# A change to a kernel

A Trainium2 kernel in raw Bass. Each change is traced through the code before it is run; then its result is given, and at the end why.

## The inputs

From the reference program:

~~~python
D_MODEL = 2048
BATCH = 1
SEQ = 512
DEPTH = 1
DEC_BATCH = 1
DEC_SEQ = 32
PAST_LEN = 512
CHUNK = 64
MIX_WIDTH = D_MODEL
A_DK = 64
A_DV = 2 * A_DK
A_HEADS = (MIX_WIDTH // 2) // A_DV
B_DH = 64
B_HEADS = (MIX_WIDTH // 2) // B_DH
B_KV_HEADS = B_HEADS // 4
B_GROUP = B_HEADS // B_KV_HEADS
WINDOW = 128
WINDOW_CHUNKS = WINDOW // CHUNK
D_FF = ((11 * D_MODEL // 4) + 127) // 128 * 128
CONV_W = 3
Q_BLOCK = 128
EPS = 1e-6
NEG = -1e30
A_QW = A_HEADS * 2 * A_DK
A_KW = A_HEADS * 2 * A_DK
A_VW = A_HEADS * A_DV
B_QW = B_HEADS * B_DH
B_KW = B_KV_HEADS * B_DH
B_VW = B_KV_HEADS * B_DH
IN_WIDTH = A_QW + A_KW + A_VW + B_QW + B_KW + B_VW
IN_SPLITS = [A_QW, A_QW + A_KW, A_QW + A_KW + A_VW, A_QW + A_KW + A_VW + B_QW,
             A_QW + A_KW + A_VW + B_QW + B_KW]
kernel_name = 'hybrid_diffattn_sinkswa_convffn_stream'
~~~

The reference program's inputs, by name, type and shape:

~~~text
x_prompt: float32 [1, 512, 2048]
x_sample: float32 [1, 32, 2048]
cache_a_k: float32 [1, 1, 512, 8, 128]
cache_a_v: float32 [1, 1, 512, 8, 128]
cache_b_k: float32 [1, 1, 128, 4, 64]
cache_b_v: float32 [1, 1, 128, 4, 64]
state_conv: float32 [1, 1, 2, 11264]
c_prompt: float32 [1, 2048]
c_sample: float32 [1, 2048]
w_mod: float32 [1, 2048, 12288]
b_mod: float32 [1, 12288]
g_attn: float32 [1, 2048]
w_in: float32 [1, 2048, 4608]
lambda_q1: float32 [1, 64]
lambda_k1: float32 [1, 64]
lambda_q2: float32 [1, 64]
lambda_k2: float32 [1, 64]
subln_g: float32 [1, 128]
sinks: float32 [1, 16]
w_out: float32 [1, 2048, 2048]
g_ffn: float32 [1, 2048]
w_up: float32 [1, 2048, 11264]
conv_w: float32 [1, 3, 11264]
conv_b: float32 [1, 11264]
w_down: float32 [1, 5632, 2048]
g_final: float32 [2048]
~~~

## The kernel

This version passes the check below. Parts that the changes do not touch are left out, as marked.

~~~python
from contextlib import ExitStack
import concourse.bass as bass
from concourse import mybir
F32 = mybir.dt.float32
F32R = mybir.dt.float32r
ALU = mybir.AluOpType
ACT = mybir.ActivationFunctionType
P = 128
D = 2048
KT = D // P
TP, TS = 512, 32
T = TP + TS
QT = TP // P
H0 = T // 2
HALF = [(0, H0), (H0, T - H0)]
PIECES = [[(0, H0, 0)], [(H0, TP - H0, 0), (TP, TS, 1)]]
BLK = 8
CW = BLK * P
NR = 4
NW = 4
PAST = 512
CHUNK = 64
A_HEADS, A_DK, A_DV = 8, 64, 128
# ... lines 24 to 26 left out
DFF = 5632
FT = DFF // P
GRP = 4
# ... lines 30 to 33 left out
LOWEST = -3.0e38
ZSLABS = 36
ZH = 2 * ZSLABS
OH = 2 * KT
# ... lines 38 to 44 stand in the diff
EG = 512
EGT = EG // P
E_GROUPS = MOD_EARLY // EGT
EK = CW // EG
EPG = KT // EK
EC = E_GROUPS * EPG
# ... lines 51 to 62 left out
TURNS = [(h, i) for h in range(A_HEADS) for i in range(6)]
# ... lines 64 to 72 left out
    for u, first in ((0, 54), (1, 56), (2, 58), (4, 66), (5, 68), (6, 70)):
# ... lines 74 to 80 left out
    for hf in range(ZH):
# ... lines 82 to 106 left out
def pv_blocks(t):
# ... lines 108 to 116 left out
    first = (P, 0, 0, [(129 * e, P, "new", 0, 64 * e, 64, 64 * e, P * e) for e in range(2)])
# ... lines 118 to 123 left out
for _k, (_hf, _p, _n, _t, _x) in enumerate(SLOTS):
# ... lines 125 to 135 left out
def next_ahead(k):
    t = SLOTS[k + 1][3] if k + 1 < len(SLOTS) else None
    return t if t is not None and scored_ahead(t) else None
def prev_out(k, back):
    t = SLOTS[k - back][3] if k >= back else None
    return t if t is not None and has_out(t) else None
X_AT = 8
# ... lines 143 to 153 stand in the diff
    c = [n for n, h in enumerate(LATE_AT) if h == hf]
    if parts == 1:
        return c[:1], c[1:]
    return (c[:1] if part == 0 else c[1:] if part == 1 else []), []
def early_tile(g):
    return (SC_A if g % 2 else SH_A) + EGT * (g // 2)
STREAM = [("e", _e) for _e in range(EC)] + [("w", 0), ("w", 1)]
for _hf in range(ZH + OH):
    _late = [("mod", _n) for _n, _h in enumerate(LATE_AT) if _h == _hf]
    STREAM += _late[:1]
# ... lines 164 to 184 stand in the diff
def build(nc, A, O):
    w_in, w_out, w_mod = A["w_in"][0], A["w_out"][0], A["w_mod"][0]
    w_up, w_down = A["w_up"][0], A["w_down"][0]
    scratch = nc.dram_tensor("x_transposed", (KT, P, T), F32, kind="Internal").ap()
    ctx = ExitStack()
    with ctx:
        def on(stack, name, shape, dt=F32):
            return stack.enter_context(nc.sbuf_tensor(name, shape, dt))
        def sem(name):
            return ctx.enter_context(nc.semaphore(name))
        w_raw = [on(ctx, f"w_raw{i}", [P, CW]) for i in range(NR)]
        w_hi = [on(ctx, f"w_hi{i}", [P, CW], F32R) for i in range(NW)]
        w_lo = [on(ctx, f"w_lo{i}", [P, CW], F32R) for i in range(NW)]
        cols = on(ctx, "cols", [P, 9, P])
        mod = on(ctx, "mod", [P, MOD_TILES, 2])
        cs = on(ctx, "cs", [P, KT, 2])
        ident = on(ctx, "ident", [P, P])
        ones = on(ctx, "ones", [P, P])
# ... lines 203 to 206 left out
        CT, BT, GT, CONV_W, CONV_B, STATE = 0, 1, 2, 3, 6, 7
# ... lines 208 to 232 left out
        past_kT = on(st1, "past_kT", [P, 4 * P])
        scores = [on(st1, f"scores{i}", [P, 1024]) for i in range(2)]
        probsT = on(st1, "probsT", [P, 512])
        o_raw = on(st1, "o_raw", [P, P])
# ... lines 237 to 245 stand in the diff
        gsub = on(st1, "gsub", [P, P])
        st1.close()
        st2 = ExitStack()
        x1 = on(st2, "x1", [P, KT, T])
        st3 = st2
        ext = [on(st3, f"ext{i}", [P, TP + 2 * (TS + 2)]) for i in range(2)]
        cv = [on(st3, f"cv{i}", [P, T + 2]) for i in range(2)]
        n2_st = ExitStack()
        n2_sq, n2_acc, n2_rstd = [on(n2_st, f"n2_{x}", [P, T]) for x in ("sq", "acc", "rstd")]
        n2_st.close()
        y_hi = [on(st3, "y_hi0", [P, GRP, T], F32R)]
        y_lo = [on(st3, "y_lo0", [P, GRP, T], F32R)]
# ... lines 258 to 265 stand in the diff
        h2_t, h2_h = (lambda i, b=b: b[i % 2][:, H0 * (i // 2 % 2):H0 * (i // 2 % 2) + H0] for b in (cv, ext))
        f_sq, f_sum = cv, ext[1][:, 0:T]
        ps = ctx.enter_context(nc.psum_tensor("ps", [P, 8, 512], F32))
        psw = ps[:, :, :].rearrange("p b n -> p (b n)")
        def bank(b, n=1):
            return psw[:, 512 * b:512 * (b + n)]
        G = [bank(0), bank(1)]
        S = [bank(2, 2), bank(4, 2)]
        def out_bank(hf):
            return bank(hf % (2 if hf < ZH else 4))
# ... lines 276 to 280 left out
        ld_raw = [sem(f"ld_raw{i}") for i in range(NR)]
# ... lines 282 to 284 left out
        m_used, m_late, mod_ok = sem("m_used"), sem("m_late"), sem("mod_ok")
        late_d, late_act, late_p, n_aff2 = sem("late_d"), sem("late_act"), sem("late_p"), sem("n_aff2")
        n_mul, n_aff, n_hi, x_ok = sem("n_mul"), sem("n_aff"), sem("n_hi"), sem("x_ok")
        act_own, dve_own, pool_own = sem("act_own"), sem("dve_own"), sem("pool_own")
        s_hi, s_lo = sem("s_hi"), sem("s_lo")
# ... lines 290 to 298 left out
        u_done, u_ev, c_gate, c_val, c_silu, y_mul, y_hi_ok, y_ok = (
            sem(x) for x in ("u_done", "u_ev", "c_gate", "c_val", "c_silu", "y_mul", "y_hi_ok", "y_ok"))
        d_done, d_ev = sem("d_done"), sem("d_ev")
# ... lines 302 to 319 left out
        def _(sp):
            def slot_free(old):
                if old[0] != "mod":
                    sp.wait_ge(s_lo, old[1] + 1 + (EC if old[0] == "w" else 0))
                else:
                    sp.wait_ge(late_d, LK * (old[1] + 1))
                    sp.wait_ge(late_act, old[1] + 1)
            for r, x in enumerate(STREAM):
                slot = r % NR
                q = (r - X_AT - NR - 5) // 4
                if r % 4 == 1 and 0 <= q < 4:
                    sp.wait_ge(xt_ev, 4 * q + 4)
# ... lines 332 to 335 left out
                dst = w_raw[slot][:, :].rearrange("p (k n) -> p k n", n=P)
                if x[0] == "e":
                    c0, r0 = P * early_tile(x[1] // EPG), EK * P * (x[1] % EPG)
                    sp.dma_start(w_raw[slot][:, :].rearrange("p (k n) -> p k n", n=EG),
                                 w_mod[r0:r0 + EK * P, c0:c0 + EG].rearrange("(k p) n -> p k n", p=P)
                                 ).then_inc(ld_raw[slot], 16)
                elif x[0] == "mod":
                    c0, r0 = P * MOD_EARLY + LG * (x[1] // LPG), LK * P * (x[1] % LPG)
                    sp.dma_start(w_raw[slot][:, :].rearrange("p (k n) -> p k n", n=LG),
                                 w_mod[r0:r0 + LK * P, c0:c0 + LG].rearrange("(k p) n -> p k n", p=P)
                                 ).then_inc(ld_raw[slot], 16)
                elif x[1] < ZH:
                    s, half = x[1] // 2, x[1] % 2
                    at = 0
                    for c0, n in w_in_cols(s):
                        src = w_in[1024 * half:1024 * half + 1024, c0:c0 + n]
# ... lines 352 to 357 stand in the diff
                        sp.dma_start(dst, w_out[0:1024, P * n:P * n + P].rearrange("(k p) n -> p k n", p=P)
                                     ).then_inc(ld_raw[slot], 16)
                    else:
                        for u in range(2):
                            for m in range(2):
                                r0 = 1024 + 512 * m + 256 * u
                                src = w_out[r0:r0 + 256, P * n:P * n + P]
                                sp.dma_start(dst[64 * u:64 * u + 64, 4 * m:4 * m + 4, :],
                                             src.rearrange("(i p) n -> p i n", p=64)
# ... lines 367 to 376 stand in the diff
            def down(c, nth, g, n0_):
                slot = c % NR
                sp.wait_ge(s_lo, nth - NR + 1)
# ... lines 380 to 388 stand in the diff
                        up(6 * jj + n, i * 24 + (SC0 + 16 + 6 * jj + n), (i + 1) * GRP + jj, n % 2, DFF * (n // 2))
                    for n in range(2):
                        down(6 * jj + 4 + n, i * 24 + (SC0 + 16 + 6 * jj + 4 + n), i, 4 * jj + 2 * n)
            for n in range(8):
                down(n, SC0 + 16 + 24 * (NG - 1) + n, NG - 1, 2 * n)
            for t, ready, n in ((0, f_scd, 1), (2, f_sca, 1), (1, f_scd, 2), (3, f_sca, 2)):
                sp.wait_ge(ready, n)
                sp.dma_start(O["y_p"][0, P * t:P * t + P, :], y_nat[:, t, :]).then_inc(store, 16)
            sp.wait_ge(f_scd, 3)
            sp.dma_start(O["y_s"][0], y_nat[0:TS, QT, :]).then_inc(store, 16)
            sp.wait_ge(store, 16 * (QT + 1))
        @block.gpsimd
        def _(pool):
# ... lines 402 to 406 left out
            pool.memset(ones[:, :], 1.0).then_inc(consts, 1)
# ... lines 408 to 413 left out
            pool.tensor_tensor(pair[0:4, :], ident[0:4, 0:2], ident[0:4, 2:4], ALU.add).then_inc(consts, 1)
            tiled = lambda a: a.rearrange("(k p) -> k p", p=P)
            pool.dma_start(rows[0:MOD_TILES, BT, :], tiled(A["b_mod"][0])).then_inc(ld_rows, 16)
# ... lines 417 to 428 left out
            for kt in range(KT):
# ... lines 430 to 432 left out
                pool.tensor_tensor(n0_sq[kt % 2][:, :], xT[:, kt, :], xT[:, kt, :], ALU.mult).then_inc(sq_mul, 1)
# ... lines 434 to 442 left out
            for kt in range(KT):
                pool.tensor_tensor(xT[:, kt, :], xT[:, kt, :], n0_rstd[:, :], ALU.mult).then_inc(n_mul, 1)
# ... lines 445 to 448 left out
            def natural(ki, item):
# ... lines 450 to 453 left out
                if item == "s":
                    lo = 0 if ki < A_HEADS else P - TS
                    for x, b, sm in (("v", v_nat[ki % 2], st_v), ("k", k_nat, st_k)):
                        if ki < A_HEADS:
                            dst = O[f"a{x}_s"][0, 0, :, ki, :]
                        else:
                            m = ki - A_HEADS
                            dst = O[f"b{x}_s"][0, 0, lo:, 2 * m:2 * m + 2, :].rearrange("t h d -> t (h d)")
                        pool.dma_start(dst, b[0:TS, 4 * P:5 * P]).then_inc(sm, 16)
                elif ki < A_HEADS:
                    dst = O[f"a{item}_p"][0, 0, :, ki, :].rearrange("(t p) d -> p t d", p=P)
                    pool.dma_start(dst, buf[:, 0:512].rearrange("p (t d) -> p t d", d=P)).then_inc(sem_, 16)
                else:
                    m = ki - A_HEADS
                    dst = O[f"b{item}_p"][0, 0, :, 2 * m:2 * m + 2, :].rearrange("t h d -> t (h d)")
                    pool.dma_start(dst, buf[:, 384:512]).then_inc(sem_, 16)
# ... lines 470 to 513 left out
            def late_add(n):
                g, p = n // LPG, n % LPG
                if p == 0 and g >= 2:
                    pool.wait_ge(m_late, LGT * (g - 1))
# ... lines 518 to 528 stand in the diff
            table(0)
            next_table, next_pk, next_pv = 1, 1, 1
            for k, (hf, part, parts, t, item) in enumerate(SLOTS):
                pt = prev_out(k, 1)
# ... lines 533 to 556 left out
            pool.wait_ge(t_score, len(TURNS))
# ... lines 558 to 565 left out
            for n in range(LATE1, LATE1 + LATE2):
                late_add(n)
            for kt in range(KT):
                i = KT + kt
                pool.wait_ge(n_mul, KT + i + 1)
# ... lines 571 to 576 stand in the diff
                    pool.tensor_tensor(f_sum, f_sq[0][:, 0:T], f_sq[1][:, 0:T], ALU.add).then_inc(f_add, 1)
                elif kt > 1:
                    pool.wait_ge(f_add, kt - 1)
                    pool.tensor_tensor(f_sum, f_sum, f_sq[kt % 2][:, 0:T], ALU.add).then_inc(f_add, 1)
            pool.wait_ge(uc_ev, 1)
            for r in range(4):
                dst = O["conv_p" if r < 2 else "conv_s"][0, 0, r % 2, :].rearrange("(j p) -> j p", p=P)
                pool.dma_start(dst, u_rows[0:2 * FT, r, :]).then_inc(st_conv, 16)
# ... lines 585 to 587 left out
        def _(act):
# ... lines 589 to 600 left out
            act.activation(cs[:, :, :].rearrange("p k g -> p g k"),
                           cols[:, CT, 0:2 * KT].rearrange("p (g k) -> p g k", g=2), ACT.Silu).then_inc(cs_ok, 1)
# ... lines 603 to 605 left out
            def root(n, dst):
                act.wait_ge(ss_ok, n + 1)
                act.activation(dst, bank(4 if n else 0, 2)[:, 0:T], ACT.Sqrt, bias=eps, scale=1.0 / D).then_inc(sd_ok, 1)
            def hi(c, raw, count):
                act.wait_ge(ld_raw[raw], count)
                act.activation(w_hi[c % NW][:, :], w_raw[raw][:, :], ACT.Copy).then_inc(s_hi, 1)
            def hi_early(c):
                if c >= NW:
                    act.wait_ge(g_done, 2 * ((c - NW) // 2) + 2)
                else:
                    act.wait_ge(m_used, EC - NW + c + 1)
                hi(c, RAW_OF[("w", c)] % NR, LOADED[("w", c)])
            def group_out(g):
# ... lines 619 to 621 left out
                act.activation(mod_rows[g % 2][0:4, :], bank(7 - g % 2)[0:4, :], ACT.Copy).then_inc(e_ev, 1)
# ... lines 623 to 635 left out
            for e in range(EC):
# ... lines 637 to 642 left out
                if 0 <= kt < KT:
                    act.wait_ge(xt_t, kt + 1)
                    act.activation(xT[:, kt, :], bank(2 * (kt % 2), 2)[:, 0:T], ACT.Copy).then_inc(xt_ev, 1)
# ... lines 646 to 648 left out
                if e == SUM_AT + LAG:
                    root(0, n0_rstd[:, :])
                if e in NORM_AT:
                    h_hi(NORM_AT[e])
# ... lines 653 to 665 stand in the diff
                act.wait_ge(t_ttr, t + 1)
                st = stats[:, t % 4, :]
                for np_, _pc, sc, n, _tc, _e, _q, _k, i in segments(t):
                    n += 0 if is_a(t) else 1
# ... lines 670 to 681 left out
            for k, (hf, part, parts, t, item) in enumerate(SLOTS):
                pt, pp = prev_out(k, 1), prev_out(k, 2)
                if t is not None and scored_ahead(t):
                    softmax_exp(t)
                if pt is not None and is_a(pt):
                    act.wait_ge(b6_done, USE6[("p", pt)])
                    if pv_blocks(pt)[0][0] == P:
                        n = P * len(pv_blocks(pt)[0][3])
                        act.activation(probsT[:, 0:n], B6[:, 0:n], ACT.Copy).then_inc(b6_free, 1)
                    else:
                        act.activation(probsT[:, 0:P], B6[:, 0:P], ACT.Copy)
# ... lines 693 to 699 stand in the diff
                                             B7[:, 256 + c:256 + c + n], ACT.Copy)
                    ins.then_inc(t_otev, 1)
                if t is not None and not scored_ahead(t):
                    softmax_exp(t)
                if hf is not None and part == 0 and hf + 2 < FC0:
# ... lines 705 to 708 left out
                if hf is None:
                    for kt in TAIL_SPLITS[k - TAIL]:
                        act.wait_ge(g_done, ZH)
                        act.wait_ge(t_otev, len(OUTS) if kt == KT - 1 else OUT_COUNT[4 * (kt - 8) + 51] if kt >= 8
                                    else OUT_COUNT[6 * kt + 5])
                        act.activation(x_hi[:, kt, :], oT[:, kt, :], ACT.Copy).then_inc(n_hi, 1)
                if pt is not None:
                    act.wait_ge(t_pv, OUT_COUNT[pt])
                    act.wait_ge(t_comb, OUT_COUNT[pt])
                    st = stats[:, pt % 4, :]
                    if is_a(pt):
# ... lines 720 to 722 left out
                        act.activation(square[0:n, :], B7[0:n, 0:P], ACT.Square, scale=inv,
                                       accum_out=st[0:n, 17:18]).then_inc(t_o, 1)
# ... lines 725 to 731 left out
                if item:
# ... lines 733 to 746 left out
                    else:
                        c0 = 0 if ki < A_HEADS else 3 * P
                        act.activation(k_nat[:, c0:512], B6[:, c0:512], ACT.Copy).then_inc(b6_free, 1)
                for n in end:
                    late_mul(n)
            for hf in range(ZH, ZH + OH):
                if hf + 2 < FC0:
                    hi_early(hf + 2)
                for x in late_of(hf, 0, 1):
                    for n in x:
# ... lines 757 to 763 stand in the diff
            hi_ffn((1, None))
            act.wait_ge(g_done, ZH + OH)
            hi_ffn((2, None))
            hi_ffn((3, None))
            root(1, n2_rstd[:, :])
            def h2_affine(i):
                kt, src, dst = i % KT, h2_t(i), h2_h(i)
# ... lines 771 to 774 left out
                act.activation(dst[:, 0:c], src[:, 0:c], ACT.Identity, bias=mod[:, SH_F + kt, 0:1],
                               scale=mod[:, SC_F + kt, 0:1]).then_inc(h2_ok, 1)
# ... lines 777 to 788 left out
            def u_copy(x, h, count):
                act.wait_ge(u_done, count)
                for a, n, g in PIECES[h]:
                    ins = act.activation(ext[x][:, a + 2 + 2 * g:a + 2 + 2 * g + n],
                                         bank(2 * x + h)[:, a - HALF[h][0]:a - HALF[h][0] + n], ACT.Copy)
                ins.then_inc(u_ev, 1)
            def hidden(J, par, jj, f, has_down):
                at = lambda n: (f[0] + n, f[1])
# ... lines 797 to 807 stand in the diff
                    act.wait_ge(c_val, J)
                u_copy(1, 0, J * 4 + (2 if first else 3))
                u_copy(1, 1, J * 4 + 4)
                if has_down:
                    hi_ffn(at(6))
                    hi_ffn(at(7))
                act.wait_ge(c_gate, J + 1)
                act.activation(cv[0][:, :], cv[0][:, :], ACT.Silu).then_inc(c_silu, 1)
                act.wait_ge(y_mul, J + 1)
                for a, n, g in ((0, TP, 0), (TP, TS, 1)):
                    ins = act.activation(y_hi[par][:, jj, a:a + n], cv[1][:, a + 2 * g:a + 2 * g + n], ACT.Copy)
# ... lines 819 to 824 stand in the diff
                        hidden(i * (2 * GRP) + (GRP * (gg + 1) + jj), (gg + 1) % 2, jj,
                               (4 * GRP + 24 * gg + 6 * jj, i), True)
            def squares(kts):
                for kt in kts:
                    act.wait_ge(d_ev, 4 + 8 * GRP * (NG - 1) + 2 * kt + 2)
# ... lines 830 to 865 left out
        def _(dve):
# ... lines 867 to 871 left out
            def row_out(i):
                n = ROW_COUNTS[i]
                dve.wait_ge(rows_t, i + 1)
                dve.tensor_copy(cols[:, i, 0:n], psw[:, 2048 + P * i:2048 + P * i + n]).then_inc(rows_ev, 1)
# ... lines 876 to 912 left out
            def lo(c, raw, nth):
                dve.wait_ge(s_hi, nth + 1)
                dve.tensor_tensor(w_lo[c % NW][:, :], w_raw[raw][:, :], w_hi[c % NW][:, :].bitcast(F32), ALU.subtract
                                  ).then_inc(s_lo, 1)
# ... lines 917 to 961 left out
            lo(0, RAW_OF[("w", 0)] % NR, EC)
            lo(1, RAW_OF[("w", 1)] % NR, EC + 1)
            group_mod(E_GROUPS - 1)
            for kt in range(len(NORM_AT), KT):
# ... lines 966 to 978 stand in the diff
                dve.wait_ge(ld_raw[RAW_OF[x] % NR], LOADED[x])
                if n % LPG == 0 and g >= 2:
                    dve.wait_ge(m_late, LGT * (g - 1))
                if n == LATE1:
                    dve.wait_ge(x_ok, 2 * KT)
                for k in range(LK):
# ... lines 985 to 994 stand in the diff
                dve.wait_ge(g_done, hf + 1)
                x, i = SLABS[hf // 2]
                buf = zq[i % 2] if x == "q" else zk[i % 2] if x == "k" else zv
                a, n = HALF[hf % 2]
                ins = dve.tensor_scalar(buf[:, a:a + n], G[hf % 2][:, 0:n], SCALE if x == "q" else 1.0, None, ALU.mult)
                (late_out(hf) or ins).then_inc(g_free, 1)
            def softmax_max(t):
# ... lines 1002 to 1006 left out
                st, sb, segs = stats[:, t % 4, :], scores[t % 2], segments(t)
# ... lines 1008 to 1011 left out
                for np_, pc, sc, n, tc, e, _q, _k, c in segs:
                    first = LOWEST if is_a(t) else sinks[0:np_, head(e):head(e) + 1]
# ... lines 1014 to 1022 left out
            def combine(t):
                qi, i = TURNS[t]
                dve.wait_ge(t_exp, t + 1)
                st = stats[:, t % 4, :]
# ... lines 1027 to 1044 left out
            for k, (hf, part, parts, t, item) in enumerate(SLOTS):
# ... lines 1046 to 1048 left out
                if hf == 5:
                    dve.wait_ge(ld_sub, 16)
                    dve.tensor_scalar(gsub[:, :], gsub[:, :], 1.0 - LAMBDA_INIT, None, ALU.mult).then_inc(small_ok, 1)
# ... lines 1052 to 1079 left out
                if pt is not None and is_a(pt):
                    dve.wait_ge(t_rstd, OUT_A[pt])
                    n = pv_blocks(pt)[0][0]
                    dve.scalar_tensor_tensor(out=o_norm[0:n, 0:P], in0=o_raw[0:n, :], scalar=stats[0:n, pt % 4, 19:20],
                                             in1=gsub[0:n, :], op0=ALU.mult, op1=ALU.mult).then_inc(t_on_a, 1)
# ... lines 1085 to 1092 left out
            for hf in range(ZH, ZH + OH):
# ... lines 1094 to 1101 left out
                for x in late_of(hf, 0, 1):
                    for c in x:
                        late_sum(c)
                if h:
                    dve.wait_ge(g_free, hf + 1)
                    add_square(n, x1, n2_sq[:, :], n2_acc[:, :])
            dve.wait_ge(g_free, ZH + OH)
# ... lines 1109 to 1114 stand in the diff
            inverse(1, n2_rstd[:, :])
            dve.wait_ge(mod_ok, KT // EGT + 1)
# ... lines 1117 to 1124 stand in the diff
                                .rearrange("p a b -> p (a b)")).then_inc(ext_ok, 1)
                dve.wait_ge(ext_ok, J * 2 + (x + 1))
                dve.tensor_copy(u_last[:, bass.ds(tile, 1), :].rearrange("p o (a b) -> p (o a) b", b=2),
                                ext[x][:, TP:TP + 2 * (TS + 2)].rearrange("p (a b) -> p a b", b=TS + 2)[:, :, 0:2])
                w = lambda i: cols[:, CONV_W + i, bass.ds(tile, 1)]
                dve.tensor_scalar(cv[x][:, :], ext[x][:, 2:T + 4], w(2), cols[:, CONV_B, bass.ds(tile, 1)],
                                  ALU.mult, ALU.add).then_inc(cv_ok, 1)
                dve.wait_ge(cv_ok, J * 4 + (2 * x + 1))
                dve.scalar_tensor_tensor(out=cv[x][:, :], in0=ext[x][:, 1:T + 3], scalar=w(1), in1=cv[x][:, :],
                                         op0=ALU.mult, op1=ALU.add).then_inc(cv_ok, 1)
                dve.wait_ge(cv_ok, J * 4 + (2 * x + 2))
                dve.scalar_tensor_tensor(out=cv[x][:, :], in0=ext[x][:, 0:T + 2], scalar=w(0), in1=cv[x][:, :],
                                         op0=ALU.mult, op1=ALU.add).then_inc(done, 1)
            def down_out(q, jj, Jd):
                dve.wait_ge(d_done, Jd * 8 + (q + 1))
# ... lines 1140 to 1150 stand in the diff
                conv(1, J, c_val)
                out = (lambda q: down_out(q, jj, J - GRP)) if has_down else (lambda q: None)
                out(0)
                dve.wait_ge(c_val, J + 1)
                dve.wait_ge(c_silu, J + 1)
                dve.tensor_tensor(cv[1][:, :], cv[0][:, :], cv[1][:, :], ALU.mult).then_inc(y_mul, 1)
# ... lines 1157 to 1162 left out
                dve.wait_ge(y_hi_ok, J + 1)
                for a, n, g in ((0, TP, 0), (TP, TS, 1)):
                    ins = dve.tensor_tensor(y_lo[par][:, jj, a:a + n], cv[1][:, a + 2 * g:a + 2 * g + n],
                                            y_hi[par][:, jj, a:a + n].bitcast(F32), ALU.subtract)
                ins.then_inc(y_ok, 1)
                for q in range(4, 8):
# ... lines 1169 to 1174 stand in the diff
                        hidden(i * (2 * GRP) + (GRP * (gg + 1) + jj), (gg + 1) % 2, jj,
                               (4 * GRP + 24 * gg + 6 * jj, i), True)
            lo_ffn((LAST_DOWN + 2, None))
            lo_ffn((LAST_DOWN + 3, None))
            for n in range(8):
                for q in range(4 * (n % 2), 4 * (n % 2) + 4):
                    down_out(q, n // 2, GRP * (NG - 1) + n // 2)
                for kt in (2 * n, 2 * n + 1):
                    dve.wait_ge(d_ev, 4 + 8 * GRP * (NG - 1) + 2 * kt + 2)
                    if kt >= 2:
                        dve.wait_ge(f_t, kt - 1)
                    dve.tensor_scalar(xg[kt % 2][:, :], x1[:, kt, :], cols[:, GT, 2 * KT + kt:2 * KT + kt + 1], None,
                                      ALU.mult).then_inc(f_mul, 1)
# ... lines 1188 to 1199 left out
        def _(pe):
# ... lines 1201 to 1206 left out
            def sum_squares(n, acc):
# ... lines 1208 to 1210 left out
                pe.matmul(bank(b + 1)[:, 0:TS], ones[:, :], acc[:, TP:T], start=True, stop=True).then_inc(ss_ok, 1)
            def group_columns(g):
# ... lines 1213 to 1215 left out
                for t in range(EGT):
                    col = 2 * (early_tile(g) + t)
                    mm = pe.matmul(bank(5)[:, col:col + 2], mod_rows[g % 2][0:4, P * t:P * t + P], pair[0:4, :],
                                   start=True, stop=True)
                mm.then_inc(e_t, 1)
            pe.wait_ge(c_lo, 1)
            for e in range(EC):
                g, first = e // EPG, e % EPG == 0
# ... lines 1224 to 1227 left out
                pe.wait_ge(s_lo, e + 1)
                for k in range(EK):
                    kt = EK * (e % EPG) + k
                    for part in (w_hi, w_lo):
                        mm = pe.matmul(bank(7 - g % 2)[0:4, :], c_parts[:, kt, :], part[e % NW][:, EG * k:EG * k + EG],
                                       start=(kt == 0 and part is w_hi), stop=(kt == KT - 1 and part is w_lo))
                mm.then_inc(m_used, 1)
# ... lines 1235 to 1251 left out
                if e % EPG == LAG and e >= EPG:
                    group_columns(g - 1)
            group_columns(E_GROUPS - 1)
            def products(out, n, hi_w, lo_w, hi_x, lo_x, first, last):
# ... lines 1256 to 1268 stand in the diff
                for kt in kts:
                    c = 2 * s + kt // BLK
                    if kt == 0:
                        if hf >= 2:
                            pe.wait_ge(g_free, hf - 1 if hf < ZH + 2 else max(hf - 3, ZH))
# ... lines 1274 to 1280 stand in the diff
                        pe.wait_ge(x_ok, (KT if hf else 0) + kt + 1)
                    w = slice(P * (kt % BLK), P * (kt % BLK) + P)
                    mm = products(out_bank(hf), n, w_hi[c % NW][:, w], w_lo[c % NW][:, w], x_hi[:, kt, a:a + n],
                                  x_lo[:, kt, a:a + n], kt == 0, kt == KT - 1)
                    if kt == KT - 1:
                        mm.then_inc(g_done, 1)
            def z_ready(ki_or_qi, what):
                pe.wait_ge(g_free, 2 * SLAB_OF[(what, ki_or_qi)] + 2)
            def score(t):
# ... lines 1290 to 1295 left out
                for np_, pc, _sc, _n, _tc, e, q0, keys, _c in segments(t):
                    r = slice(64 * e, 64 * e + 64)
                    for src, k0, n in keys:
# ... lines 1299 to 1301 left out
                        mm = pe.matmul(S[t % 2][0:np_, pc:pc + n], zq[qi % 2][r, q0:q0 + np_], kk,
                                       start=True, stop=True)
                        pc += n
                mm.then_inc(t_score, 1)
# ... lines 1306 to 1308 left out
            def turn_probs(t):
# ... lines 1310 to 1314 left out
                for np_, _c, _tok, blocks in pv_blocks(t):
                    for sc, n, _src, _tile, _vc, _vn, _oc, tc in blocks:
                        mm = pe.transpose(B6[0:n, tc:tc + np_], scores[t % 2][0:np_, sc:sc + n], ident[0:np_, 0:np_])
                mm.then_inc(b6_done, 1)
            def values(t):
                ki = kv_of(TURNS[t][0])
                pe.wait_ge(b6_free, max(USE6[("p", t)], USE6[("x", ki, "s" if TURNS[t][1] >= 3 else "v")]))
# ... lines 1322 to 1324 left out
                for np_, _c, tok, blocks in pv_blocks(t):
                    if tok == TP:
                        pe.wait_ge(ld_pv, 16 * (ki + 1))
                    for j, (_sc, n, src, tile, vc, vn, oc, tc) in enumerate(blocks):
                        v = (past_v if src == "past" else v_nat[ki % 2])[0:n, P * tile + vc:P * tile + vc + vn]
                        first = j == 0 or blocks[j - 1][6] != oc
                        last = j == len(blocks) - 1 or blocks[j + 1][6] != oc
                        mm = pe.matmul(B7[0:np_, oc:oc + vn], probsT[0:n, tc:tc + np_], v, start=first, stop=last)
                mm.then_inc(t_pv, 1)
            def turn_output(t):
# ... lines 1335 to 1338 left out
                for np_, c, _tok, _b in pv_blocks(t):
                    mm = pe.transpose(B7[:, 256 + c:256 + c + np_], o_norm[0:np_, c:c + P], ident[0:np_, 0:np_])
                mm.then_inc(t_ot, 1)
            def kv_item(ki, x):
                z_ready(ki, "v" if x in "vs" else "k")
                bank6(USE6[("x", ki, x)])
                if x == "v":
                    for t in range(QT):
                        mm = pe.transpose(B6[:, P * t:P * t + P], zv[:, P * t:P * t + P], ident[:, :])
                elif x == "s":
                    pe.transpose(B6[0:TS, 0:P], zv[:, TP:T], ident[:, :])
                    mm = pe.transpose(B6[0:TS, P:2 * P], zk[ki % 2][:, TP:T], ident[:, :])
                elif x == "p":
                    pe.wait_ge(ld_pk, 16 * (ki + 1))
                    for t in range(4 if ki < A_HEADS else 1):
                        mm = pe.transpose(B6[:, P * t:P * t + P], past_k[:, P * t:P * t + P], ident[:, :])
                else:
                    for t in range(0 if ki < A_HEADS else 3, QT):
                        mm = pe.transpose(B6[:, P * t:P * t + P], zk[ki % 2][:, P * t:P * t + P], ident[:, :])
                mm.then_inc(b6_done, 1)
            for k, (hf, part, parts, t, item) in enumerate(SLOTS):
                pt, pp = prev_out(k, 1), prev_out(k, 2)
# ... lines 1361 to 1388 left out
            pe.wait_ge(g_free, ZH + OH)
            def lo_ready(f):
                n, i = f
                pe.wait_ge(s_lo, SC0 + n + 1 if i is None else i * LOOP_CHUNKS + (SC0 + n + 1))
            def up(J, f, x, halves=(0, 1)):
                for h in halves:
                    a, n = HALF[h]
                    if not isinstance(J, int) or J:
                        pe.wait_ge(u_ev, J * 4 + (2 * x + h - 3))
                    for kt in range(KT):
                        c = f[0] + 2 * x + kt // BLK
                        if kt % BLK == 0 and h == 0:
                            lo_ready((c, f[1]))
                        if isinstance(J, int) and J == 0 and x == 0:
                            pe.wait_ge(x_ok, 2 * KT + KT * h + kt + 1)
                        w = slice(P * (kt % BLK), P * (kt % BLK) + P)
                        mm = products(bank(2 * x + h), n, w_hi[c % NW][:, w], w_lo[c % NW][:, w], x_hi[:, kt, a:a + n],
                                      x_lo[:, kt, a:a + n], kt == 0, kt == KT - 1)
                    mm.then_inc(u_done, 1)
            def down(Jd, f, par, halves=range(8)):
                for q in halves:
# ... lines 1410 to 1412 left out
                    pe.wait_ge(d_ev, Jd * 8 + (q + 1))
                    a, n = HALF[h]
                    for kt in range(GRP):
                        w = slice(256 * kt + P * nn, 256 * kt + P * nn + P)
                        mm = products(bank(4 + q % 4), n, w_hi[c % NW][:, w], w_lo[c % NW][:, w], y_hi[par][:, kt, a:a + n],
                                      y_lo[par][:, kt, a:a + n], kt == 0, kt == GRP - 1)
                    mm.then_inc(d_done, 1)
            for h in range(2):
# ... lines 1421 to 1428 stand in the diff
                        J = i * (2 * GRP) + (GRP * (gg + 1) + jj)
                        f = (4 * GRP + 24 * gg + 6 * jj, i)
                        up(J, f, 0)
                        up(J, f, 1)
                        if jj == 0:
                            pe.wait_ge(y_ok, J)
# ... lines 1435 to 1454 left out
            for t in range(QT + 1):
                n = P if t < QT else TS
                mm = pe.matmul(bank(0)[0:n, t:t + 1], f_sum[:, P * t:P * t + n], ones[:, 0:1], start=True, stop=True)
            mm.then_inc(f_sum_t, 1)
            pe.wait_ge(c_val, FT)
            for r in range(4):
                mm = pe.transpose(bank(3)[0:2 * FT, P * r:P * r + P], u_last[:, :, r], ident[:, :])
            mm.then_inc(uc_t, 1)
# ... lines 1463 to 1470 left out
def kernel(**inputs):
# ... lines 1472 to 1476 left out
    for name in _INS:
        a = np.ascontiguousarray(inputs[name])
        arrays[f"in_{name}"] = a
        A[name] = nc.dram_tensor(f"in_{name}", a.shape, mybir.dt.from_np(a.dtype), kind="ExternalInput").ap()
    for name, shape in _OUTS:
        O[name] = nc.dram_tensor(f"out_{name}", shape, F32, kind="ExternalOutput").ap()
# ... lines 1483 to 1485 left out
~~~

## The check

Each version is built for the chip and then run in the instruction-level simulator with its race detector on. The run must end, and the outputs must be finite and agree with the reference within bounds. A version can fail by a data race, a semaphore race, a deadlock, NaN or inf, wrong values, a read of memory that it has not written, or a refusal by the build. The simulator fills memory that was never written with NaN and refuses most reads of bytes that still belong to an earlier tile. The race detector takes semaphore waits and drains, with what follows from them, as order. Queue order serves between TensorE's matmuls and transposes, except in the row-tile case below; on another engine it does not order a compute instruction's write after an earlier compute instruction's read, whatever the distance. It also counts as data races, when nothing orders them, two engines on one PSUM bank and 32-partition quadrant, reads included; two matmuls from different row tiles of one tiling mode into one bank and quadrant; and two Pool instructions in which different Q7 cores both read or both write the same 16 partitions, the cores being counted from each operand's start partition. A wait on an engine's compute instruction covers its earlier compute instructions. Most reads of SBUF or PSUM bytes last written under another tensor's name are refused, padding included.

## Change 1, to the kernel above

~~~diff
--- before.py
+++ after.py
@@ -38,7 +38,7 @@
 MOD_EARLY = 32
 MOD_TILES = 96
 SH_A, SC_A, GT_A, SH_F, SC_F, GT_F = range(0, MOD_TILES, KT)
-LG = 256
+LG = 512
 LGT = LG // P
 LK = CW // LG
 LPG = KT // LK
@@ -143,11 +143,14 @@
 SUM_AT = X_AT + KT + 2
 LAG = NW
 NORM_AT = {34 + 2 * k if k < 8 else 57 + 2 * (k - 8): k for k in range(12)}
-LATE1 = 24 * LPG
-LATE2 = (MOD_TILES - MOD_EARLY) // LGT * LPG - LATE1
-LATE_AT = [3 + n * 60 // LATE1 for n in range(LATE1)] + [ZH + 1 + n * 28 // LATE2 for n in range(LATE2)]
-SUM_OF = {LATE_AT[LPG * g + LPG - 1] + 2 + t: (g, t) for g in range((LATE1 + LATE2) // LPG) for t in range(LGT)}
-assert len(SUM_OF) == (LATE1 + LATE2) // LPG * LGT and max(SUM_OF) < ZH + OH
+LATE1 = 10 * LPG
+LATE2 = 4 * LPG
+LATE3 = 2 * LPG
+LSUM = 2
+LATE_AT = [2 + n * 48 // LATE1 for n in range(LATE1)] + [ZH + 1 + n * 28 // LATE2 for n in range(LATE2)]
+SUM_OF = {LATE_AT[LPG * g + LPG - 1] + 2 + t: (g, LSUM * t)
+          for g in range((LATE1 + LATE2) // LPG) for t in range(LGT // LSUM)}
+assert len(SUM_OF) == (LATE1 + LATE2) // LPG * LGT // LSUM and max(SUM_OF) < ZH + OH
 def late_of(hf, part, parts):
     if hf is None:
         return [], []
@@ -164,21 +167,34 @@
     if _hf + 2 < ZH + OH:
         STREAM.append(("w", _hf + 2))
     STREAM += _late[1:]
+FC0 = ZH + OH
+HEAD = 4 * GRP
+HEAD_LATE = {}
+for _j in range(GRP):
+    for _q in range(2):
+        HEAD_LATE[_j, _q] = [LATE1 + LATE2 + 4 * _j + 2 * _q + _i for _i in range(2)]
+STREAM += [("w", FC0 + _n) for _n in range(4)]
+for _j in range(GRP):
+    for _q in range(2):
+        if _j:
+            STREAM.append(("w", FC0 + 4 * _j + 2 + _q))
+        STREAM += [("mod", _n) for _n in HEAD_LATE[_j, _q]]
+    if _j + 1 < GRP:
+        STREAM += [("w", FC0 + 4 * _j + 4), ("w", FC0 + 4 * _j + 5)]
 RAW_OF = {x: r for r, x in enumerate(STREAM)}
 def chunk_dmas(c):
     if c < ZH:
         x, qi = SLABS[c // 2]
         return 2 if x == "q" and qi >= A_HEADS else 1
-    return 4 if c % 2 else 1
+    return 4 if c < FC0 and c % 2 else 1
 LOADED = {}
 _count = [0] * NR
 for _r, _x in enumerate(STREAM):
     _count[_r % NR] += 16 * (chunk_dmas(_x[1]) if _x[0] == "w" else 1)
     LOADED[_x] = _count[_r % NR]
 FFN_RAW = list(_count)
-FC0 = ZH + OH
 SC0 = EC + FC0
-assert len(STREAM) % NR == FC0 % NR == EC % NR == 0
+assert len(STREAM) % NR == FC0 % NR == EC % NR == HEAD % NR == 0
 LOOP_CHUNKS = 2 * GRP * 6
 LAST_DOWN = 4 * GRP + LOOP_CHUNKS * (NG - 1) // 2
 ROW_COUNTS = [2 * KT, MOD_TILES, 3 * KT] + [2 * FT] * 6
@@ -237,9 +253,6 @@
         o_norm = on(st1, "o_norm", [P, 2 * P])
         square = on(st1, "square", [P, P])
         oT = on(st1, "oT", [P, KT, T])
-        late = oT[:, KT - 4:KT, :].rearrange("p k n -> p (k n)")
-        acc_d, acc_p = ([late[:, LG * (2 * x + i):LG * (2 * x + i) + LG] for i in range(2)] for x in range(2))
-        late_prod = late[:, 4 * LG:4 * LG + CW]
         tab_a = on(st1, "tab_a", [P, TAB])
         tab_b = on(st1, "tab_b", [P, 256])
         tab = [on(st1, f"tab{i}", [P, TAB]) for i in range(2)]
@@ -258,8 +271,20 @@
         fin_st = ExitStack()
         xg = [on(fin_st, f"xg{i}", [P, T]) for i in range(2)]
         fin_st.close()
+        late_st = ExitStack()
+        late_f = on(late_st, "late_f", [P, 4096])
+        late_st.close()
         y_hi.append(on(st3, "y_hi1", [P, GRP, T], F32R))
         y_lo.append(on(st3, "y_lo1", [P, GRP, T], F32R))
+        late_z = oT[:, KT - 8:KT, :].rearrange("p k n -> p (k n)")
+        def late_at(n, first, size):
+            return (late_z if n < LATE1 else late_f)[:, first:first + size]
+        def acc_d(g):
+            return late_at(LPG * g, LG * (g % 2), LG)
+        def acc_p(g):
+            return late_at(LPG * g, LG * (2 + g % 2), LG)
+        def late_prod(n, k):
+            return late_at(n, 2048 + CW * (n % 2) + LG * k, LG)
         u_last = on(st3, "u_last", [P, 2 * FT, 4])
         u_rows = on(st3, "u_rows", [P, 4, P])
         st3.close()
@@ -352,6 +377,11 @@
                         sp.dma_start(dst[:, :, at:at + n], src.rearrange("(k p) n -> p k n", p=P)
                                      ).then_inc(ld_raw[slot], 16)
                         at += n
+                elif x[1] >= FC0:
+                    n = x[1] - FC0
+                    c0, r0 = DFF * (n % 4 // 2) + P * (n // 4), 1024 * (n % 2)
+                    sp.dma_start(dst, w_up[r0:r0 + 1024, c0:c0 + P].rearrange("(k p) n -> p k n", p=P)
+                                 ).then_inc(ld_raw[slot], 16)
                 else:
                     n, half = (x[1] - ZH) // 2, x[1] % 2
                     if half == 0:
@@ -367,10 +397,7 @@
                                              ).then_inc(ld_raw[slot], 16)
             def up(c, nth, j, k, base):
                 slot = c % NR
-                if isinstance(nth, int) and nth - SC0 < NR:
-                    slot_free(STREAM[nth - SC0 - NR])
-                else:
-                    sp.wait_ge(s_lo, nth - NR + 1)
+                sp.wait_ge(s_lo, nth - NR + 1)
                 sp.dma_start(w_raw[slot][:, :].rearrange("p (k n) -> p k n", n=P),
                              w_up[1024 * k:1024 * k + 1024, bass.ds(base + P * j, P)]
                              .rearrange("(k p) n -> p k n", p=P)).then_inc(ld_raw[slot], 16)
@@ -380,9 +407,8 @@
                 sp.dma_start(w_raw[slot][:, :].rearrange("p (k n) -> p k n", n=256),
                              w_down[bass.ds(g * (GRP * P), GRP * P), P * n0_:P * n0_ + 256]
                              .rearrange("(k p) n -> p k n", p=P)).then_inc(ld_raw[slot], 16)
-            for j in range(GRP):
-                for n in range(4):
-                    up(4 * j + n, SC0 + 4 * j + n, j, n % 2, DFF * (n // 2))
+            for x in STREAM[-NR:]:
+                slot_free(x)
             with sp.Fori(0, NG - 1) as i:
                 for jj in range(GRP):
                     for n in range(4):
@@ -518,11 +544,12 @@
                 if n == LATE1:
                     pool.wait_ge(x_ok, 2 * KT)
                 pool.wait_ge(late_act, n + 1)
-                acc, prod = acc_p[g % 2], lambda k: late_prod[:, LG * k:LG * k + LG]
+                acc = acc_p(g)
                 if n:
                     pool.wait_ge(late_p, n)
                 for k in range(1 if p == 0 else 0, LK):
-                    ins = pool.tensor_tensor(acc, prod(0) if p == 0 and k == 1 else acc, prod(k), ALU.add)
+                    ins = pool.tensor_tensor(acc, late_prod(n, 0) if p == 0 and k == 1 else acc, late_prod(n, k),
+                                             ALU.add)
                     if k < LK - 1:
                         step(ins)
                 ins.then_inc(late_p, 1)
@@ -571,6 +598,8 @@
                 pool.wait_ge(x_ok, 2 * KT + i - 3)
                 pool.tensor_scalar(h2_h(i)[:, TP - H0:T - H0], h2_t(i)[:, TP - H0:T - H0], mod[:, SC_F + kt, 1:2],
                                    mod[:, SH_F + kt, 1:2], ALU.mult, ALU.add).then_inc(h2_sample, 1)
+            for n in range(LATE1 + LATE2, LATE1 + LATE2 + LATE3):
+                late_add(n)
             for kt in range(KT):
                 pool.wait_ge(f_square, kt + 1)
                 if kt == 1:
@@ -653,13 +682,13 @@
             def late_mul(n):
                 x = ("mod", n)
                 act.wait_ge(ld_raw[RAW_OF[x] % NR], LOADED[x])
-                if n:
-                    act.wait_ge(late_p, n)
+                if n >= 2:
+                    act.wait_ge(late_p, n - 1)
                 if n == LATE1:
                     act.wait_ge(x_ok, 2 * KT)
                 for k in range(LK):
                     kt = LK * (n % LPG) + k
-                    ins = act.activation(late_prod[:, LG * k:LG * k + LG], w_raw[RAW_OF[x] % NR][:, LG * k:LG * k + LG],
+                    ins = act.activation(late_prod(n, k), w_raw[RAW_OF[x] % NR][:, LG * k:LG * k + LG],
                                          ACT.Copy, scale=cs[:, kt, 1:2])
                 ins.then_inc(late_act, 1)
             def softmax_exp(t):
@@ -693,7 +722,7 @@
                         act.activation(probsT[0:TS, P:P + TS], B6[0:TS, P:P + TS], ACT.Copy).then_inc(b6_free, 1)
                 if pp is not None:
                     act.wait_ge(t_ot, OUT_COUNT[pp])
-                    if TURNS[pp][0] >= KT - 4:
+                    if TURNS[pp][0] >= KT - 8:
                         act.wait_ge(m_late, LATE1 // LPG * LGT)
                     for n, c, tok, _b in pv_blocks(pp):
                         ins = act.activation(oT[:, TURNS[pp][0], tok:tok + n],
@@ -757,7 +786,10 @@
                         late_mul(n)
             def hi_ffn(f):
                 n, i = f
-                count = FFN_RAW[n % NR] + 16 * (n // NR + 1)
+                if n < HEAD and i is None:
+                    hi(n, RAW_OF[("w", FC0 + n)] % NR, LOADED[("w", FC0 + n)])
+                    return
+                count = FFN_RAW[n % NR] + 16 * ((n - HEAD) // NR + 1)
                 hi(n, n % NR, count if i is None else i * (LOOP_CHUNKS // NR * 16) + count)
             act.wait_ge(g_done, ZH + OH - 2)
             hi_ffn((0, None))
@@ -797,11 +829,17 @@
                 first = isinstance(J, int) and J == 0
                 act.wait_ge(u_done, J * 4 + 1)
                 if not first:
-                    hi_ffn(at(2))
-                    hi_ffn(at(3))
+                    for q in range(2):
+                        hi_ffn(at(2 + q))
+                        if not has_down:
+                            for n in HEAD_LATE[jj, q]:
+                                late_mul(n)
                     act.wait_ge(c_gate, J)
                 u_copy(0, 0, J * 4 + 1)
                 u_copy(0, 1, J * 4 + (3 if first else 2))
+                if first:
+                    for n in HEAD_LATE[0, 0] + HEAD_LATE[0, 1]:
+                        late_mul(n)
                 hi_ffn(at(4))
                 hi_ffn(at(5))
                 if not first:
@@ -819,6 +857,7 @@
                 ins.then_inc(y_hi_ok, 1)
             for jj in range(GRP):
                 hidden(jj, 0, jj, (4 * jj, None), False)
+            act.wait_ge(m_late, (LATE1 + LATE2 + LATE3) // LPG * LGT)
             with act.Fori(0, (NG - 1) // 2) as i:
                 for gg in range(2):
                     for jj in range(GRP):
@@ -966,13 +1005,16 @@
                 h_lo(kt)
             def lo_early(c):
                 lo(c, RAW_OF[("w", c)] % NR, EC + c)
+            def late_cols(tile, n, b):
+                for st in range(2):
+                    ins = dve.tensor_tensor(mod[:, tile:tile + n, st], b[:, H0 + st:H0 + 2 * n:2],
+                                            cols[:, BT, tile:tile + n], ALU.add)
+                return ins
             def late_out(hf):
                 if hf not in SUM_OF:
                     return None
                 g, t = SUM_OF[hf]
-                tile = MOD_EARLY + LGT * g + t
-                return dve.tensor_scalar(mod[:, tile, :], out_bank(hf)[:, H0:H0 + 2], cols[:, BT, tile:tile + 1], None,
-                                         ALU.add)
+                return late_cols(MOD_EARLY + LGT * g + t, LSUM, out_bank(hf))
             def late_sum(n):
                 x = ("mod", n)
                 g = n // LPG
@@ -985,10 +1027,10 @@
                     kt = LK * (n % LPG) + k
                     w, c = w_raw[RAW_OF[x] % NR][:, LG * k:LG * k + LG], cs[:, kt, 0:1]
                     if kt == 0:
-                        ins = dve.tensor_scalar(acc_d[g % 2], w, c, None, ALU.mult)
+                        ins = dve.tensor_scalar(acc_d(g), w, c, None, ALU.mult)
                     else:
                         dve.wait_ge(late_d, KT * g + kt)
-                        ins = dve.scalar_tensor_tensor(out=acc_d[g % 2], in0=w, scalar=c, in1=acc_d[g % 2],
+                        ins = dve.scalar_tensor_tensor(out=acc_d(g), in0=w, scalar=c, in1=acc_d(g),
                                                        op0=ALU.mult, op1=ALU.add)
                     ins.then_inc(late_d, 1)
             def z_out(hf):
@@ -1109,6 +1151,9 @@
             scales(SC_F, KT, KT)
             def lo_ffn(f):
                 n, i = f
+                if n < HEAD and i is None:
+                    lo(n, RAW_OF[("w", FC0 + n)] % NR, SC0 + n)
+                    return
                 lo(n, n % NR, SC0 + n if i is None else i * LOOP_CHUNKS + (SC0 + n))
             for n in range(4):
                 lo_ffn((n, None))
@@ -1117,8 +1162,7 @@
             normalise()
             dve.wait_ge(x_ok, 4 * KT)
             for x in range(2):
-                ins = dve.memset(ext[x][:, 0:2], 0.0)
-            ins.then_inc(d_ev, 4)
+                dve.memset(ext[x][:, 0:2], 0.0)
             def conv(x, J, done):
                 tile = J + FT * x
                 dve.tensor_copy(ext[x][:, TP + 2:TP + 4], cols[:, STATE:STATE + 2, bass.ds(tile, 1)]
@@ -1140,11 +1184,18 @@
                 gated(4 * jj + q // 2, q % 2, bank(4 + q % 4), GT_F).then_inc(d_ev, 1)
             def hidden(J, par, jj, f, has_down):
                 at = lambda n: (f[0] + n, f[1])
-                if not isinstance(J, int) or J:
-                    lo_ffn(at(2))
-                    lo_ffn(at(3))
+                first = isinstance(J, int) and J == 0
+                if not first:
+                    for q in range(2):
+                        lo_ffn(at(2 + q))
+                        if not has_down:
+                            for n in HEAD_LATE[jj, q]:
+                                late_sum(n)
                 dve.wait_ge(u_ev, J * 4 + 2)
                 conv(0, J, c_gate)
+                if first:
+                    for n in HEAD_LATE[0, 0] + HEAD_LATE[0, 1]:
+                        late_sum(n)
                 lo_ffn(at(4))
                 lo_ffn(at(5))
                 dve.wait_ge(u_ev, J * 4 + 4)
@@ -1169,6 +1220,10 @@
                     out(q)
             for jj in range(GRP):
                 hidden(jj, 0, jj, (4 * jj, None), False)
+            for g in range((LATE1 + LATE2) // LPG, (LATE1 + LATE2 + LATE3) // LPG):
+                dve.wait_ge(m_late, LGT * (g + 1))
+                ins = late_cols(MOD_EARLY + LGT * g, LGT, bank(4 + g % 2))
+            ins.then_inc(d_ev, 4)
             with dve.Fori(0, (NG - 1) // 2) as i:
                 for gg in range(2):
                     for jj in range(GRP):
@@ -1256,13 +1311,15 @@
                 pe.matmul(out[:, 0:n], hi_w, hi_x, start=first, stop=False)
                 pe.matmul(out[:, 0:n], hi_w, lo_x, start=False, stop=False)
                 return pe.matmul(out[:, 0:n], lo_w, hi_x, start=False, stop=last)
-            def late_tile(g, t, hf):
+            def late_tile(g, t, n, b):
                 pe.wait_ge(late_d, KT * (g + 1))
                 pe.wait_ge(late_p, LPG * (g + 1))
-                for st, acc in enumerate((acc_d, acc_p)):
-                    mm = pe.matmul(out_bank(hf)[:, H0 + st:H0 + st + 1], acc[g % 2][:, P * t:P * t + P], ones[:, 0:1],
-                                   start=True, stop=True)
-                mm.then_inc(m_late, 1)
+                for i in range(n):
+                    for st, acc in enumerate((acc_d(g), acc_p(g))):
+                        c = H0 + 2 * i + st
+                        mm = pe.matmul(b[:, c:c + 1], acc[:, P * (t + i):P * (t + i) + P], ones[:, 0:1],
+                                       start=True, stop=True)
+                mm.then_inc(m_late, n)
             def tiles(hf, kts):
                 s, h = hf // 2, hf % 2
                 a, n = HALF[h]
@@ -1274,7 +1331,7 @@
                         if hf == ZH + 2:
                             pe.wait_ge(t_ttr, len(TURNS))
                         if hf in SUM_OF:
-                            late_tile(*SUM_OF[hf], hf)
+                            late_tile(*SUM_OF[hf], LSUM, out_bank(hf))
                     if kt % BLK == 0 and h == 0:
                         pe.wait_ge(s_lo, EC + c + 1)
                     if hf in (0, ZH):
@@ -1421,8 +1478,11 @@
                 up(0, (0, None), 0, (h,))
                 up(0, (0, None), 1, (h,))
             for jj in range(1, GRP):
+                if jj == GRP - 1:
+                    late_tile((LATE1 + LATE2) // LPG, 0, LGT, bank(4))
                 up(jj, (4 * jj, None), 0)
                 up(jj, (4 * jj, None), 1)
+            late_tile((LATE1 + LATE2) // LPG + 1, 0, LGT, bank(5))
             with pe.Fori(0, (NG - 1) // 2) as i:
                 for gg in range(2):
                     for jj in range(GRP):
~~~

### Trace

1. Hunks in order.
- Constants: LG=512, so LGT=4, LK=2, LPG=8.
- Schedule: LATE1=80, LATE2=32, LATE3=16, LSUM=2; new LATE_AT, SUM_OF.
- STREAM: takes in 16 FFN head chunks and mods 112..127; FC0, HEAD, chunk_dmas and the assert move with it.
- Buffers: the late view of oT becomes `late_z` (8 tiles of oT) and `late_f` (16 KiB under y_hi1/y_lo1); products are double-buffered.
- SP: head `up` loads move into the stream; `slot_free(STREAM[-NR:])`.
- Pool: new accessors; LATE3 adds after the h2 work.
- ACT: late_mul waits on `late_p, n - 1`; the oT guard starts at KT-8; hi_ffn head branch; late_mul in hidden; an m_late wait before the loop.
- DVE: late_cols, late_sum in hidden, d_ev's 4 moved from the ext memset to the last late_cols.
- PE: late_tile does n tiles, and groups 14 and 15 go to banks 4 and 5.

2. Schedule. 64 late tiles / 4 = 16 groups × 8 = 128 chunks = 80+32+16. LATE_AT runs 2..49 for LATE1 (n=79: 2+47) and 73..100 for LATE2. SUM_OF: g=0 ends at n=7, hf 6, so hf 8,9; g=1 at 13,14; g=9 at 51,52; g=10 at 81,82; g=13 at 102,103. There are 28 distinct keys, max 103 < 104, so the assert holds. At most two chunks fall on one hf, which the c[:1]/c[1:] split covers.

3. STREAM length: EC=8·8=64, 104 attention/out chunks, 112 mods, 32 in the head: 312 = 4·78. FC0=104, HEAD=16. All moduli are zero.

4. Does the head stream match consumption? Stream: w0..3, mod112..115, w4,w5, w6, mod116,117, w7, mod118,119, w8,w9, and so on, ending w14, mod124,125, w15, mod126,127. DVE does lo 0..3, then hidden(0): conv, late_sum 112..115, lo 4,5; hidden(1): lo 6, 116,117, lo 7, 118,119, later lo 8,9. ACT has the same order. Old "w" entry FC0+n frees on s_lo ≥ FC0+n+1+64 = SC0+n+1, the count lo gives for nth=SC0+n. A mod frees on late_d 2(n+1), and late_sum increments LK=2. Orders agree.

5. After the stream, SP frees mod125, w15, mod126, mod127, one per slot. The loop's chunk 16 is in slot 0; hi_ffn((16,None)) waits FFN_RAW[0]+16·((16-16)//4+1), and FFN_RAW counts the whole stream. Chunk 20 waits s_lo SC0+17, the lo of chunk 16. Source address for n=14: c0 = 5632·1+128·3, r0=0, which is jj=3, value half, first K half: correct. `chunk_dmas` gives 1 for c ≥ FC0, matching the one DMA.

6. Could PE, ACT, DVE and Pool lock in the head? late_tile(14) precedes up(3) and needs late_d 240 and late_p 120, i.e. chunks 112..119, done in hidden(0) and hidden(1). Those need u_done 5 and raw data; up(0), up(1), up(2) are already issued. up(2) needs lo 8,9 from hidden(1). late_sum 112 waits m_late 52 (groups 0..12, by hf 96); 120 waits 56 (group 13, by hf 103). Group 15 finishes in hidden(3); late_tile(15) follows up(3), which needs lo 14,15 only. late_mul 114 needs late_p 113, from Pool's LATE3 loop after its h2 work, which feeds the ups and needs nothing from the head. ACT's m_late 64 wait comes after all of hidden(3). No cycle appears.

7. Product double buffer: late_prod(n) begins at 2048+1024(n%2) and takes 2·512, ending at 4096 at most; late_z has 8·544=4352 columns. ACT writing n waits late_p ≥ n-1, so adds 0..n-2 are finished and the slot's previous user n-2 is consumed. Pool waits late_act n+1. With LK=2 and p=0 Pool does one add of prod 0 and 1; for p>0 two, with `step` between. Accumulator g%2 waits m_late 4(g-1), group g-2 read by PE. Closed.

8. oT sharing: late_z covers oT 8..15. ACT waits m_late ≥ 40 before writing heads ≥ 8. Is that reachable? Group 9 is summed at hf 52; the printed B starts begin with `(0, 54)`, and outputs come later still. PE's read of acc precedes m_late, and its late_d/late_p waits cover the DVE and Pool accesses. A stall between hf 52 and the first B output is not visible.

9. late_z starts at hf 2 rather than 3. Could its bytes still belong to the norm stage? ACT's hi_early(4) at hf 2 waits g_done ≥ 2, and hf 0 and 1 waited on x_ok for all KT. The late_mul line and DVE's position in that slot are left out, as are the earlier stack allocations, so this is open but has a plausible closing wait.

10. late_f: 4096·4=16384 B; y_hi1+y_lo1 are 2·4·544·4=17408 B, so u_last stays put and the peak does not rise through it. First users n=80 on ACT, Pool and DVE each wait `x_ok, 2 * KT`, after every oT split. It sits above x1, ext, cv and y0, so n2 (6528 B in y0's 17408 B) does not meet it. Which st1 buffers it covers cannot be totalled; the attention chain ends before x_ok 2KT. On the other side ACT waits m_late 64 before y_hi1; DVE waits it as well before y_lo1. Pool's product reads go through late_p to PE. y_hi1 and y_lo1 are written in full (512+32) before `down` reads them. Accumulators and products are written under late_f before being read: `late_at(LPG*10)` is n=80, not < LATE1.

11. PSUM. late_tile writes columns 272..275 of out_bank, beyond the 272 product columns, before the products' start; start clears bits, not data, per the Trainium skill's PSUM page. Each late column is one start/stop matmul, so lost bits do no harm. late_cols reads 272,274 for st 0 and 273,275 for st 1, the layout c=H0+2i+st. g_done orders DVE's read; g_free sits on the last late_cols. In the head, bank 4 gets 272..279, bank 5 likewise. Root's read of banks 4,5 precedes normalisation and so x_ok. DVE waits m_late 60, then 64; PE writing bank 5 during a bank 4 read uses another bank. late_cols has one PSUM input and one SBUF input with fp32 output to SBUF: legal on VectorE.

12. d_ev. `down` waits d_ev ≥ q+1 for q=0..3, now given by the last late_cols, covering both bank reads and all mod writes. GT_F tiles 88..95 are then read in `gated` after d_done, so DVE's own read-after-write is closed through PE. Who now orders the ext memsets before conv reads columns 0:2? conv's tensor_copy increments ext_ok and DVE waits for it; a wait on a later DVE instruction covers the memsets. The squares' constant 4 is unchanged.

13. Other gates: GT_A is tiles 32..47, groups 0..3, early. SC_F ends at 79, group 11, summed at hf 88,89, before `scales(SC_F...)`, which follows g_free 104. Tiles 80..87 come from groups 12,13. Each is written before use.

14. Weighing. No certain fault was found. Riskiest new access is late_f under y_hi1/y_lo1, closed by `act.wait_ge(m_late, (LATE1 + LATE2 + LATE3) // LPG * LGT)` after and x_ok 2KT before. What remains is a race or a stale region in left-out allocations at hf 2 or n=80. A pass is the forecast.

Verdict before the run: it passes the check (chance of passing: 77 in 100).

### Result

The version passed the check. It also gave the right result on a Trainium2 chip.

## Why change 1 passed

A near version failed with a data race:

~~~text
PsumBankConflict: PSUM bank conflict (core 0): DVE READ(ps) and the earlier PE WRITE(ps) both use PSUM bank 0, partitions 0-31, and nothing orders them: the earlier instruction is PE instruction #7245 and engine DVE is only synchronized with PE instructions through #7197.
Prior Instruction I-18132 :  PE Matmult out=[dt.float32@ps_set:[[4096, 128], [1, 272]]] in=[dt.float32r@x_hi_set+8160:[[8704, 128], [1, 272]], dt.float32r@w_lo1_set+896:[[1024, 128], [1, 128]]] start_tensor_calc=False stop_tensor_calc=True tile_size=(128, 128) tile_position=(0, 0)  update:S[u_done]++1
[cut]
~~~

From that version to this one:

~~~diff
--- before.py
+++ after.py
@@ -1163,6 +1163,5 @@
             dve.wait_ge(x_ok, 4 * KT)
             for x in range(2):
-                ins = dve.memset(ext[x][:, 0:2], 0.0)
-            ins.then_inc(d_ev, 4)
+                dve.memset(ext[x][:, 0:2], 0.0)
             def conv(x, J, done):
                 tile = J + FT * x
@@ -1224,5 +1223,6 @@
             for g in range((LATE1 + LATE2) // LPG, (LATE1 + LATE2 + LATE3) // LPG):
                 dve.wait_ge(m_late, LGT * (g + 1))
-                late_cols(MOD_EARLY + LGT * g, LGT, bank(3 * (g % 2)))
+                ins = late_cols(MOD_EARLY + LGT * g, LGT, bank(4 + g % 2))
+            ins.then_inc(d_ev, 4)
             with dve.Fori(0, (NG - 1) // 2) as i:
                 for gg in range(2):
@@ -1453,6 +1453,4 @@
                     if not isinstance(J, int) or J:
                         pe.wait_ge(u_ev, J * 4 + (2 * x + h - 3))
-                    if isinstance(J, int) and J == GRP - 1 and x == h:
-                        late_tile((LATE1 + LATE2) // LPG + x, 0, LGT, bank(2 * x + h))
                     for kt in range(KT):
                         c = f[0] + 2 * x + kt // BLK
@@ -1481,6 +1479,9 @@
                 up(0, (0, None), 1, (h,))
             for jj in range(1, GRP):
+                if jj == GRP - 1:
+                    late_tile((LATE1 + LATE2) // LPG, 0, LGT, bank(4))
                 up(jj, (4 * jj, None), 0)
                 up(jj, (4 * jj, None), 1)
+            late_tile((LATE1 + LATE2) // LPG + 1, 0, LGT, bank(5))
             with pe.Fori(0, (NG - 1) // 2) as i:
                 for gg in range(2):
~~~

The riskiest spot is the PSUM that groups 14 and 15 use while the FFN head runs. The skill's PSUM page calls two engines on one bank and quadrant a collision even at disjoint columns, so columns 272..279 protect nothing.

The near version put group 14 in bank 0 and group 15 in bank 3, which `up` also fills. Its DVE read them after `hidden(3)`, and `d_ev` had already been raised at the memsets. Nothing made PE wait for the read of bank 0 before its next write there. The loop's first `up` (J=4) needs `u_ev` 13 and the lo parts of chunks 16 and 17, all available during `hidden(3)`.

The message shows a write of columns 0..271 in bank 0 at #7245, with DVE synchronised only through #7197. The gap of 48 is one series of 16×3 products. The write is likely that J=4 series; the message does not name the DVE line, but the late read of bank 0 fits.

This version reads `bank(4 + g % 2)`. In the printed FFN code only `down` reuses those banks, after `pe.wait_ge(d_ev, Jd * 8 + (q + 1))`. The first 4 of `d_ev` now come from `ins.then_inc(d_ev, 4)` after the last `late_cols`, so both reads finish first. `up` in banks 0..3 may run meanwhile. `m_late` orders PE's writes before the reads.

The trace in hindsight. The forecast was right. Step 12 decided it: the last `late_cols` raises `d_ev`, covering both bank reads before `down`. Step 14 nevertheless ranked `late_f` as the riskiest access, not the banks.

One false statement, in step 6: "up(3), which needs lo 14,15 only". up(3) starts at f=12 and needs lo 12..15; `hidden(2)` issues 12 and 13. There is still no cycle. Step 9 is loose too: the printed `x_ok` wait stands under `if hf in (0, ZH):`, so hf 1 has no such wait of its own and is not shown to have "waited on x_ok".

Steps 8, 9 and 10 rested partly on left-out lines: the slots, the early hf 2 start and the allocations under `late_f`. The simulator run shows no fault there under its checks, and the one chip run gave the right result.

To carry over. When a new read of a PSUM bank is placed in a stage that reuses banks, find the wait that holds TensorE's next write to that bank and check that its increment follows the read; unused columns of the bank give no protection.
